# A change to a kernel

A Trainium2 kernel in Tile. Each change is traced through the code before it is run; then its result is given, and at the end why.

## The inputs

From the reference program:

~~~python
D_MODEL = 1024
BATCH = 1
SEQ = 1024
DEPTH = 1
RET_HEADS = 8
RET_DK = 64
RET_DV = 128
RET_CHUNK = 128
ROPE_BASE = 10000.0
SB_HEADS = 8
SB_DH = 64
SB_BLOCK = 128
PEER_HEADS = 8
N_KEYS = 128
N_EXPERTS = N_KEYS * N_KEYS
PEER_TOPK = 16
PEER_DKEY = 256
PEER_CHUNK = 128
EPS = 1e-6
RET_QK = RET_HEADS * RET_DK
RET_V = RET_HEADS * RET_DV
SB_W = SB_HEADS * SB_DH
IN_SIZES = (RET_QK, RET_QK, RET_V, RET_V, SB_W, SB_W, SB_W, D_MODEL, D_MODEL)
IN_WIDTH = sum(IN_SIZES)
kernel_name = 'hybrid_retention_stickbreak_peer'
_drawn_inputs = setup_inputs
def setup_inputs(seed: int = 0) -> dict:
    key = jax.random.key(seed)
    ks = jax.random.split(key, 17)
    f = jnp.float32
    nrm = lambda k, shape, s: jax.random.normal(k, shape, f) * s
    gain = lambda k, shape: 1.0 + 0.02 * jax.random.normal(k, shape, f)
    return {
        'x': jax.random.normal(ks[0], (BATCH, SEQ, D_MODEL), f),
        'norm_attn': gain(ks[1], (DEPTH, D_MODEL)),
        'w_in': nrm(ks[2], (DEPTH, D_MODEL, IN_WIDTH), D_MODEL ** -0.5),
        'ret_q_norm': gain(ks[3], (DEPTH, RET_DK)),
        'ret_k_norm': gain(ks[4], (DEPTH, RET_DK)),
        'ret_group_norm': gain(ks[5], (DEPTH, RET_V)),
        'sb_q_norm': gain(ks[6], (DEPTH, SB_DH)),
        'sb_k_norm': gain(ks[7], (DEPTH, SB_DH)),
        'w_branch_ret': nrm(ks[8], (DEPTH, RET_V, D_MODEL), RET_V ** -0.5),
        'w_branch_sb': nrm(ks[9], (DEPTH, SB_W, D_MODEL), SB_W ** -0.5),
        'w_out': nrm(ks[10], (DEPTH, D_MODEL, D_MODEL), D_MODEL ** -0.5),
        'norm_ffn': gain(ks[11], (DEPTH, D_MODEL)),
        'peer_w_q': nrm(ks[12], (DEPTH, D_MODEL, PEER_HEADS * PEER_DKEY), D_MODEL ** -0.5),
        'peer_sub_keys_1': nrm(ks[13], (DEPTH, N_KEYS, PEER_DKEY // 2), (PEER_DKEY // 2) ** -0.5),
        'peer_sub_keys_2': nrm(ks[14], (DEPTH, N_KEYS, PEER_DKEY // 2), (PEER_DKEY // 2) ** -0.5),
        'peer_u': nrm(ks[15], (DEPTH, N_EXPERTS, D_MODEL), D_MODEL ** -0.5),
        'peer_v': nrm(ks[16], (DEPTH, N_EXPERTS, D_MODEL), PEER_HEADS ** -0.5),
    }
def setup_inputs(seed=0):
    import zlib
    import numpy as np
    out = dict(_drawn_inputs(seed))
    spreads = {}
    factors = {'ret_q_norm': 3.516,
     'ret_k_norm': 11.625,
     'ret_group_norm': 10.359,
     'sb_q_norm': 22.538,
     'sb_k_norm': 25.818,
     'norm_ffn': 9.863}
    for name, (base, spread) in spreads.items():
        noise = np.random.default_rng([zlib.crc32(name.encode()), seed]).standard_normal(out[name].shape)
        drawn = base * np.exp(spread * noise) if base else spread * noise
        out[name] = __import__('jax').numpy.asarray(drawn.astype(out[name].dtype))
    for name, factor in factors.items():
        out[name] = (out[name] * factor).astype(out[name].dtype)
    return out
~~~

## The kernel

This version passes the check below.

~~~python
import math
from contextlib import ExitStack
import concourse.bass as bass
import concourse.tile as tile
from concourse import mybir
from concourse._compat import with_exitstack
F32 = mybir.dt.float32
F32R = mybir.dt.float32r
BF16 = mybir.dt.bfloat16
I32 = mybir.dt.int32
U32 = mybir.dt.uint32
AF = mybir.ActivationFunctionType
OP = mybir.AluOpType
AX = mybir.AxisListType
PSUM = bass.MemoryType.PSUM
DRAM = bass.MemoryType.DRAM
D = 1024
S = 1024
P = 128
KT = D // P
NB = S // P
H = 8
NKEY = 128
TOPK = 16
EPS = 1e-6
NCAND = [TOPK // (a + 1) for a in range(TOPK)]
OFFC = [sum(NCAND[:a]) for a in range(TOPK)]
NC_ALL = sum(NCAND)
PAIRS = [(a, a + 1, NCAND[a]) for a in range(8)] + [(8, 16, 1)]
C_RQ, C_RK, C_RV, C_RG, C_SQ, C_SK, C_SV, C_GA, C_GB = 0, 512, 1024, 2048, 3072, 3584, 4096, 4608, 5632
GROUPS = [(0, 3), (3, 6), (6, 8)]
FETCH = [0, 6, 7]
DENSE = [b for b in range(NB) if b not in FETCH]
def hpos(h):
    u = (h % 2) * 4 + h // 2
    return slice(u * P, (u + 1) * P)
TAIL = 28.0
GATES = 38.4
BEHIND = 40000
START, PACE = 100.0, 3.1
@with_exitstack
def layer(ctx: ExitStack, tc: tile.TileContext, a: dict, out: bass.AP, dbg=None, stop=None):
    nc = tc.nc
    V, A, G, T, DQ = nc.vector, nc.scalar, nc.gpsimd, nc.tensor, nc.sync
    dram = ctx.enter_context(tc.tile_pool(name="dram", bufs=1, space=DRAM))
    const = ctx.enter_context(tc.tile_pool(name="const", bufs=1))
    gat = ctx.enter_context(tc.tile_pool(name="gat", bufs=1))
    small = ctx.enter_context(tc.tile_pool(name="small", bufs=2))
    tl = ctx.enter_context(tc.tile_pool(name="tl", bufs=1))
    def load_const(pool, name, shape, dt=F32):
        t = pool.tile(shape, dt, name="c_" + name)
        DQ.dma_start(t, a[name])
        return t
    def row_bcast(pool, name, n):
        t = pool.tile([P, n], F32, name="b_" + name)
        DQ.dma_start(t, bass.AP(tensor=a[name].tensor, offset=a[name].offset, ap=[[0, P], [1, n]]))
        return t
    ident = load_const(const, "ident", [P, P])
    iota = load_const(const, "iota", [P, P])
    def per_block(name, shape):
        return [dram.tile(shape, F32, name=f"{name}{b}") for b in range(NB)]
    d_sq, d_sk, d_sv = (per_block(n, [P, 512]) for n in ("d_sq", "d_sk", "d_sv"))
    d_rq, d_rk = (per_block(n, [P, 512]) for n in ("d_rq", "d_rk"))
    d_rv, d_yn, d_x1, d_hn = (per_block(n, [P, D]) for n in ("d_rv", "d_yn", "d_x1", "d_hn"))
    d_sel = per_block("d_sel", [P, 3, P])
    ND = len(DENSE) * P
    d_hT = [[dram.tile([P, ND], F32, name=f"d_hT{u}_{k}") for k in range(KT)] for u in range(2)]
    d_G = dram.tile([P, P, ND], F32, name="d_G")
    ready = []
    g_idx = {b: gat.tile([P, P], I32, name=f"g_idx{b}") for b in FETCH}
    g_gate = {b: gat.tile([P, P], F32, name=f"g_gate{b}") for b in FETCH}
    SETS = {AF.Exp: "natural_log_exp_and_others", AF.Ln: "natural_log_exp_and_others",
            AF.Silu: "silu_and_others", AF.Sigmoid: "sigmoid_and_others",
            AF.Gelu_apprx_tanh: "gelu_apprx_tanh_and_others"}
    table = {"set": None, "load": None, "since": []}
    order = mybir.DependencyInfo(mybir.DependencyClass.NoSync, mybir.DependencyReason.DATA)
    def act(out, in_, func, **kw):
        s = SETS.get(func)
        if s is not None and s != table["set"]:
            load = A.preload_act_table_set(s)
            for n in table["since"]:
                tc.add_manual_dep(load.ins, n, order, reason="table")
            table.update(set=s, load=load.ins.name, since=[])
        i = A.activation(out=out, in_=in_, func=func, **kw)
        if s is not None:
            tc.add_manual_dep(i.ins, table["load"], order, reason="table")
            table["since"].append(i.ins.name)
        return i
    def rstd_of(ss, n, inv):
        m = small.tile([P, n], F32, name="rs_m")
        y = small.tile([P, n], F32, name="rs_y")
        t = small.tile([P, n], F32, name="rs_t")
        V.tensor_scalar(m, ss, inv, EPS, op0=OP.mult, op1=OP.add)
        act(out=t, in_=m, func=AF.Ln)
        act(out=y, in_=t, func=AF.Exp, scale=-0.5)
        for _ in range(2):
            V.tensor_tensor(t, y, y, op=OP.mult)
            V.tensor_tensor(t, t, m, op=OP.mult)
            V.tensor_scalar(t, t, -0.5, 1.5, op0=OP.mult, op1=OP.add)
            V.tensor_tensor(y, y, t, op=OP.mult)
        return y
    def mm3(o, l, r, start, stop):
        T.matmul(o, l[0], r[0], start=start, stop=False)
        T.matmul(o, l[0], r[1], start=False, stop=False)
        T.matmul(o, l[1], r[0], start=False, stop=stop)
    def mixed(*streams):
        had = [0.0] * len(streams)
        live = set(range(len(streams)))
        while live:
            i = min(live, key=lambda j: (had[j] / streams[j][1], j))
            try:
                c = next(streams[i][0])
            except StopIteration:
                live.discard(i)
                continue
            had[i] += c
            yield c
    def main():
        es = ExitStack()
        cb = es.enter_context(tc.tile_pool(name="cbase", bufs=1))
        hp = es.enter_context(tc.tile_pool(name="heap", bufs=1))
        ps = es.enter_context(tc.tile_pool(name="ps", bufs=1, space=PSUM))
        NW, NRAW, NB12, NT4, NK2 = 6, 4, 6, 8, 6
        def b12(shape, dt=F32, name="b12"):
            return hp.tile(shape, dt, name=name, tag="b12", bufs=NB12)
        def t4(shape, dt=F32, name="t4"):
            return hp.tile(shape, dt, name=name, tag="t4", bufs=NT4)
        def bank(tag="mm"):
            return ps.tile([P, 512], F32, name=tag, tag=tag, bufs={"mm": 2, "b": 3, "z": 2, "c": 1}[tag])
        s_gt = load_const(cb, "s_gt", [P, P])
        s_neg = load_const(cb, "s_neg", [P, P])
        dmask = load_const(cb, "dmask", [P, H, P])
        qdec = load_const(cb, "qdec", [P, 4, P])
        kdec = load_const(cb, "kdec", [P, H])
        cdec = load_const(cb, "cdec", [P, 4])
        g_attn = load_const(cb, "norm_attn", [P, KT])
        g_grp = load_const(cb, "ret_group_norm", [P, H])
        g_sq = load_const(cb, "sb_q_norm2", [P, 1])
        g_sk = load_const(cb, "sb_k_norm2", [P, 1])
        keys = (load_const(cb, "key1T", [P, NKEY]), load_const(cb, "key2T", [P, NKEY]))
        gq = row_bcast(cb, "ret_q_norm", 64)
        gk = row_bcast(cb, "ret_k_norm", 64)
        state = cb.tile([P, 4, P], F32, name="state")
        V.tensor_scalar(g_sq, g_sq, 0.125, None, op0=OP.mult)
        V.tensor_scalar(gk, gk, 0.125, None, op0=OP.mult)
        def split_w(src, kt):
            parts = []
            sv = src.rearrange("(k p) n -> p k n", p=P)
            for k0 in range(0, kt, 2):
                raw = hp.tile([P, 2, 256], F32, name="wraw", bufs=NRAW)
                hi = hp.tile([P, 2, 256], F32R, name="wh", bufs=NW)
                lo = hp.tile([P, 2, 256], F32R, name="wl", bufs=NW)
                DQ.dma_start(raw, sv[:, k0:k0 + 2])
                A.copy(hi, raw)
                (G if k0 % 4 else V).tensor_sub(lo, raw, hi)
                parts.append((hi, lo))
            return lambda k, c=slice(0, 256): tuple(t[:, k % 2, c] for t in parts[k // 2])
        def rms(rows, gain=None):
            nb = len(rows)
            ss = small.tile([P, nb], F32, name="n_ss")
            for i, x in enumerate(rows):
                sq = hp.tile([P, D], BF16, name="n_sq", tag="k2", bufs=NK2)
                act(out=sq, in_=x, func=AF.Square, accum_out=ss[:, i:i + 1])
            r = rstd_of(ss, nb, 1.0 / D)
            for i, x in enumerate(rows):
                if gain is None:
                    V.tensor_scalar(x, x, r[:, i:i + 1], None, op0=OP.mult)
                else:
                    V.scalar_tensor_tensor(x, x, r[:, i:i + 1], gain, op0=OP.mult, op1=OP.mult)
        def split_T(xs, gain, dst):
            n = len(xs) * P
            for k in range(KT):
                p = bank("b")
                for i, x in enumerate(xs):
                    T.transpose(p[:, i * P:(i + 1) * P], x[:, k * P:(k + 1) * P], ident)
                if gain is None:
                    A.copy(dst[0][:, k], p[:, :n])
                    V.tensor_tensor(dst[1][:, k], p[:, :n], dst[0][:, k], op=OP.subtract)
                else:
                    act(out=dst[0][:, k], in_=p[:, :n], func=AF.Copy, scale=gain[:, k:k + 1])
                    V.scalar_tensor_tensor(dst[1][:, k], p[:, :n], gain[:, k:k + 1], dst[0][:, k],
                                           op0=OP.mult, op1=OP.subtract)
        def rows_w(src, i, w):
            p = bank()[:, 0:256]
            c = slice(i * P, (i + 1) * P)
            for k in range(KT):
                mm3(p, (src[0][:, k, c], src[1][:, k, c]), w(k), k == 0, k == KT - 1)
            return p
        def cols_w(w, u, src, kt, p, n):
            c = slice(u * P, (u + 1) * P)
            for k in range(kt):
                mm3(p[:, :n], w(k, c), (src[0][:, k], src[1][:, k]), k == 0, k == kt - 1)
            return p
        def group(b0, b1):
            nb = b1 - b0
            nt = nb * P
            hl = lambda name, kt=KT: [b12([P, kt, nt], F32R, name=f"{name}{u}") for u in range(2)]
            rows = []
            for b in range(b0, b1):
                t = t4([P, D], name="x_in")
                DQ.dma_start(t, a["x"][b * P:(b + 1) * P])
                rows.append(t)
            xnT = hl("xnT")
            rms(rows)
            split_T(rows, g_attn, xnT)
            yield 5.0 * nb
            def rows_in(col, dst):
                for u in (0, 256):
                    w = split_w(a["w_in"][:, col + u:col + u + 256], KT)
                    for i in range(nb):
                        A.copy(dst[:, i, u:u + 256], rows_w(xnT, i, w))
            def qk(col, dst, gain=None):
                buf = b12([P, 2, nb, 8, 64], name="qk_buf")
                raw, sq = buf[:, 0], buf[:, 1]
                rr = raw.rearrange("p b h d -> p b (h d)")
                rows_in(col, rr)
                act(out=sq, in_=raw, func=AF.Square)
                ss = small.tile([P, nb * 8], F32, name="qk_ss")
                V.tensor_reduce(ss, sq.rearrange("p b h d -> p (b h) d"), axis=AX.X, op=OP.add)
                r = rstd_of(ss, nb * 8, 1.0 / 64)
                r3 = raw.rearrange("p b h d -> p (b h) d")
                V.tensor_tensor(r3, r3, r.unsqueeze(2).to_broadcast([P, nb * 8, 64]), op=OP.mult)
                if gain is None:
                    for i in range(nb):
                        DQ.dma_start(dst[b0 + i], rr[:, i])
                    return
                tab = t4([P, 4, nb, 64], name="rope")
                for u, n in enumerate(("cos", "sin")):
                    DQ.dma_start(tab[:, u], a[n][b0 * P:b1 * P].rearrange("(b p) d -> p b d", p=P))
                gb = gain.unsqueeze(1)
                V.tensor_tensor(tab[:, 2], tab[:, 0], gb.to_broadcast([P, nb, 64]), op=OP.mult)
                for lo, hi in ((0, 32), (32, 0)):
                    V.tensor_tensor(tab[:, 3, :, lo:lo + 32], tab[:, 1, :, lo:lo + 32],
                                    gb[:, :, hi:hi + 32].to_broadcast([P, nb, 32]), op=OP.mult)
                for i in range(nb):
                    cs, sn = (tab[:, 2 + u, i].unsqueeze(1).to_broadcast([P, 8, 64]) for u in range(2))
                    G.tensor_tensor(sq[:, i, :, 0:32], raw[:, i, :, 32:64], sn[:, :, 0:32], op=OP.mult)
                    G.tensor_tensor(sq[:, i, :, 32:64], raw[:, i, :, 0:32], sn[:, :, 32:64], op=OP.mult)
                    V.tensor_tensor(raw[:, i], raw[:, i], cs, op=OP.mult)
                    V.tensor_tensor(raw[:, i], raw[:, i], sq[:, i], op=OP.add)
                    DQ.dma_start(dst[b0 + i], rr[:, i])
            def vv(col, dst, c):
                raw = b12([P, nb, 512], name="vv")
                rows_in(col, raw)
                for i in range(nb):
                    DQ.dma_start(dst[b0 + i][:, c:c + 512], raw[:, i])
            for f in ((qk, C_SQ, d_sq), (qk, C_SK, d_sk), (vv, C_SV, d_sv, 0)):
                f[0](*f[1:])
                yield 5.2 * nb
            sbT = b12([P, 2, 4, nt], F32R, name="sbT")
            def stick():
                nk = b1
                for pr in range(4):
                    pc = slice(pr * P, (pr + 1) * P)
                    vp = t4([P, nk, P], name="vp")
                    for b in range(nk):
                        DQ.dma_start(vp[:, b], d_sv[b][:, pc])
                    kq = b12([P, 2 * nk * P + 4 * nt], F32R, name="kq")
                    kS = kq[:, 0:2 * nk * P].rearrange("p (h n) -> p h n", h=2)
                    qS = kq[:, 2 * nk * P:].rearrange("p (u h n) -> p u h n", u=2, h=2)
                    for hh in range(2):
                        hc = slice(pr * P + hh * 64, pr * P + hh * 64 + 64)
                        for src, nn, f0, isk in ((d_sk, nk, 0, True), (d_sq, nb, b0, False)):
                            for i0 in range(0, nn, 4):
                                n = min(4, nn - i0)
                                dup = hp.tile([P, 4, 2, 64], F32, name="dup", tag="k2", bufs=NK2)
                                for i in range(n):
                                    for r in range(2):
                                        DQ.dma_start(dup[:, i, r], src[f0 + i0 + i][:, hc])
                                p = bank("b")
                                for i in range(n):
                                    T.transpose(p[:, i * P:(i + 1) * P], dup[:, i].rearrange("p r d -> p (r d)"), ident)
                                c = slice(i0 * P, (i0 + n) * P)
                                pp = p[:, :n * P]
                                if isk:
                                    act(out=kS[:, hh, c], in_=pp, func=AF.Copy, scale=g_sk[:, 0:1])
                                    V.scalar_tensor_tensor(kS[64:, hh, c], pp[64:], g_sk[64:, 0:1], kS[64:, hh, c],
                                                           op0=OP.mult, op1=OP.subtract)
                                else:
                                    act(out=qS[:, 0, hh, c], in_=pp, func=AF.Copy, scale=g_sq[:, 0:1])
                                    V.scalar_tensor_tensor(qS[:, 1, hh, c], pp, g_sq[:, 0:1], qS[:, 0, hh, c],
                                                           op0=OP.mult, op1=OP.subtract)
                    yield 1.0
                    for i in range(nb):
                        b = b0 + i
                        wd = (b + 1) * P
                        dg = slice(b * P, wd)
                        ts = slice(i * P, (i + 1) * P)
                        wT = []
                        for hh in range(2):
                            zs = t4([P, D], name="zs")
                            l = t4([P, D], name="sl")
                            for c in range(0, wd, 512):
                                e = min(wd, c + 512)
                                z = bank("z")
                                T.matmul(z[:, :e - c], qS[:, 0, hh, ts], kS[:, hh, c:e], start=True, stop=False)
                                T.matmul(z[:, :e - c], qS[:, 1, hh, ts], kS[:, hh, c:e], start=False, stop=True)
                                A.copy(zs[:, c:e], z[:, :e - c])
                            zz, ll = zs[:, :wd], l[:, :wd]
                            act(out=ll, in_=zz, func=AF.Abs)
                            act(out=ll, in_=ll, func=AF.Exp, scale=-1.0)
                            act(out=ll, in_=ll, func=AF.Ln, bias=1.0)
                            V.scalar_tensor_tensor(ll, zz, 0.0, ll, op0=OP.max, op1=OP.add)
                            V.tensor_tensor(l[:, dg], l[:, dg], s_gt, op=OP.mult)
                            V.tensor_tensor_scan(ll[:, ::-1], ll[:, ::-1], ll[:, ::-1], 0.0, op0=OP.add, op1=OP.bypass)
                            V.tensor_tensor(ll, zz, ll, op=OP.subtract)
                            V.tensor_tensor(l[:, dg], l[:, dg], s_neg, op=OP.add)
                            act(out=ll, in_=ll, func=AF.Exp)
                            w = zs.rearrange("p (j t) -> p j t", t=P)
                            for j0 in range(0, b + 1, 4):
                                n = min(4, b + 1 - j0)
                                p = bank("b")
                                for j in range(n):
                                    T.transpose(p[:, j * P:(j + 1) * P], l[:, (j0 + j) * P:(j0 + j + 1) * P], ident)
                                A.copy(w[:, j0:j0 + n], p[:, :n * P].rearrange("p (j t) -> p j t", t=P))
                            wT.append(w)
                        o = bank("c")[:, :P]
                        for j in range(b + 1):
                            for hh in range(2):
                                r = slice(hh * 64, hh * 64 + 64)
                                T.matmul(o[r], vp[:, j, r], wT[hh][:, j], start=j == 0, stop=j == b)
                        A.copy(sbT[:, 0, pr, ts], o)
                        V.tensor_tensor(sbT[:, 1, pr, ts], o, sbT[:, 0, pr, ts], op=OP.subtract)
                        yield 2.0 + 0.3 * (b + 1)
            def other():
                for f in ((qk, C_RQ, d_rq, gq), (qk, C_RK, d_rk, gk), (vv, C_RV, d_rv, 0),
                          (vv, C_RV + 512, d_rv, 512)):
                    f[0](*f[1:])
                    yield 5.2 * nb
                for i in range(nb):
                    b = b0 + i
                    rqk = t4([P, 2, 512], name="rqk")
                    rv = t4([P, D], name="rv")
                    DQ.dma_start(rqk[:, 0], d_rq[b])
                    DQ.dma_start(rqk[:, 1], d_rk[b])
                    DQ.dma_start(rv, d_rv[b])
                    rkd = hp.tile([P, H, 64], F32, name="rkd", tag="k2", bufs=NK2)
                    G.tensor_tensor(rkd, rqk[:, 1].rearrange("p (h d) -> p h d", d=64),
                                    kdec.unsqueeze(2).to_broadcast([P, H, 64]), op=OP.mult)
                    rqT = hp.tile([P, 4, P], F32, name="rqT", tag="k2", bufs=NK2)
                    rkT = hp.tile([P, 4, P], F32, name="rkT", tag="k2", bufs=NK2)
                    qdT = hp.tile([P, 4, P], F32, name="qdT", tag="k2", bufs=NK2)
                    for u, dst in ((0, rqT), (1, rkT)):
                        p = bank("b")
                        for r in range(4):
                            T.transpose(p[:, r * P:(r + 1) * P], rqk[:, u, r * P:(r + 1) * P], ident)
                        pv = p.rearrange("p (r t) -> p r t", t=P)
                        A.copy(dst, pv)
                        if b and not u:
                            V.tensor_tensor(qdT, pv, qdec, op=OP.mult)
                    mv = small.tile([P, H, 2], F32, name="mv")
                    sT = []
                    for e in range(2):
                        r = slice(64 * e, 64 * e + 64)
                        sc = bank("z")
                        for u in range(4):
                            T.matmul(sc[:, u * P:(u + 1) * P], rkT[r, u], rqT[r, u], start=True, stop=True)
                        sT.append(hp.tile([P, 4, P], F32, name="sT", tag="k2", bufs=NK2))
                        V.tensor_tensor(sT[e], sc.rearrange("p (u t) -> p u t", t=P),
                                        dmask[:, 4 * e:4 * e + 4], op=OP.mult)
                    ys = []
                    for e in range(2):
                        r = slice(64 * e, 64 * e + 64)
                        y = bank("b")
                        ys.append(y)
                        for u in range(4):
                            h = 2 * u + e
                            yo = y[:, u * P:(u + 1) * P]
                            T.matmul(yo, sT[e][:, u], rv[:, h * P:(h + 1) * P], start=True, stop=not b)
                            if b:
                                T.matmul(yo, qdT[r, u], state[r, u], start=False, stop=True)
                            st = small.tile([P, 6], F32, name="bst", bufs=4)
                            V.bn_stats(st, yo)
                            V.bn_aggr(mv[:, h], st)
                    yn = t4([P, D], name="y_n")
                    var = small.tile([P, H], F32, name="var")
                    V.tensor_copy(var, mv[:, :, 1])
                    rs = rstd_of(var, H, 1.0)
                    for h in range(H):
                        V.tensor_scalar(yn[:, h * P:(h + 1) * P], ys[h % 2][:, (h // 2) * P:(h // 2 + 1) * P],
                                        mv[:, h, 0:1], rs[:, h:h + 1], op0=OP.subtract, op1=OP.mult)
                    DQ.dma_start(d_yn[b], yn)
                    if b < NB - 1:
                        kv = bank("c")
                        for h in range(H):
                            r = slice(64 * (h % 2), 64 * (h % 2) + 64)
                            T.matmul(kv[r, (h // 2) * P:(h // 2 + 1) * P], rkd[:, h], rv[:, h * P:(h + 1) * P],
                                     start=True, stop=True)
                        for r in range(4):
                            kvr = kv[:, r * P:(r + 1) * P]
                            if b == 0:
                                V.tensor_copy(state[:, r], kvr)
                            else:
                                V.scalar_tensor_tensor(state[:, r], state[:, r], cdec[:, r:r + 1], kvr,
                                                       op0=OP.mult, op1=OP.add)
                    yield 8.0
            yield from mixed((stick(), 4 * (1 + nb * (2.3 + 0.3 * b1))), (other(), nb * (4 * 5.2 + 8)))
            mixT = hl("mixT")
            def branch(wsrc, src, kt, gcol, more):
                for d in range(KT):
                    if d % 2 == 0:
                        wg = split_w(a["w_in"][:, gcol + d * P:gcol + d * P + 256], KT)
                        w = split_w(wsrc[:, d * P:d * P + 256], kt)
                    pg = cols_w(wg, d % 2, xnT, KT, bank(), nt)
                    sg = t4([P, nt], name="sig")
                    act(out=sg, in_=pg[:, :nt], func=AF.Sigmoid)
                    pb = cols_w(w, d % 2, src, kt, bank("z"), nt)
                    m0, m1 = (m[:, d] for m in mixT)
                    V.tensor_tensor(sg, sg, pb[:, :nt], op=OP.mult)
                    if more:
                        V.tensor_tensor(sg, sg, m0.bitcast(F32), op=OP.add)
                        V.tensor_tensor(sg, sg, m1.bitcast(F32), op=OP.add)
                    A.copy(m0, sg)
                    G.tensor_tensor(m1, sg, m0, op=OP.subtract)
                    yield 2.6 * nb if more else 1.95 * nb
            yield from branch(a["w_branch_sb"], (sbT[:, 0], sbT[:, 1]), 4, C_GB, False)
            retT = hl("retT")
            for h in range(H):
                if h % 2 == 0:
                    w = split_w(a["w_in"][:, C_RG + h * P:C_RG + h * P + 256], KT)
                    yn = t4([P, nb, 2, P], name="y_n2")
                    for i in range(nb):
                        DQ.dma_start(yn[:, i].rearrange("p h d -> p (h d)"), d_yn[b0 + i][:, h * P:h * P + 256])
                p = cols_w(w, h % 2, xnT, KT, bank(), nt)
                sl = t4([P, nt], name="silu")
                act(out=sl, in_=p[:, :nt], func=AF.Silu)
                pt = bank("b")
                for i in range(nb):
                    T.transpose(pt[:, i * P:(i + 1) * P], yn[:, i, h % 2], ident)
                V.scalar_tensor_tensor(sl, pt[:, :nt], g_grp[:, h:h + 1], sl, op0=OP.mult, op1=OP.mult)
                A.copy(retT[0][:, h], sl)
                G.tensor_tensor(retT[1][:, h], sl, retT[0][:, h], op=OP.subtract)
                yield 1.35 * nb
            yield from branch(a["w_branch_ret"], retT, 8, C_GA, True)
            xs = []
            for i in range(nb):
                t = t4([P, D], name="x_in2")
                DQ.dma_start(t, a["x"][(b0 + i) * P:(b0 + i + 1) * P])
                xs.append(t)
            for c in range(0, D, 256):
                w = split_w(a["w_out"][:, c:c + 256], KT)
                for i in range(nb):
                    V.tensor_tensor(xs[i][:, c:c + 256], xs[i][:, c:c + 256], rows_w(mixT, i, w), op=OP.add)
                yield 2.6 * nb
            for i, t in enumerate(xs):
                DQ.dma_start(d_x1[b0 + i], t)
            gf = t4([P, D], name="gf")
            DQ.dma_start(gf, bass.AP(tensor=a["norm_ffn"].tensor, offset=a["norm_ffn"].offset, ap=[[0, P], [1, D]]))
            rms(xs, gf)
            for i, t in enumerate(xs):
                DQ.dma_start(d_hn[b0 + i], t)
            if stop == "base":
                return
            hT = hl("hT")
            split_T(xs, None, hT)
            mine = [b for b in DENSE if b0 <= b < b1]
            if mine:
                at, n, fr = DENSE.index(mine[0]) * P, len(mine) * P, (mine[0] - b0) * P
                for u in range(2):
                    for k in range(KT):
                        DQ.dma_start(d_hT[u][k][:, at:at + n], hT[u][:, k, fr:fr + n].bitcast(F32))
            yield 3.0 * nb
            val = tl.tile([P, nb, 2, H, TOPK], F32, name="val")
            ind = tl.tile([P, nb, 2, H, TOPK], U32, name="ind")
            for q in range(2 * H):
                if q % 2 == 0:
                    w = split_w(a["peer_w_q"][:, q * P:q * P + 256], KT)
                qT = hp.tile([P, nt], F32, name="qT", tag="k2", bufs=NK2)
                A.copy(qT, cols_w(w, q % 2, hT, KT, bank(), nt)[:, :nt])
                p = bank("z")
                for i in range(nb):
                    T.matmul(p[:, i * P:(i + 1) * P], qT[:, i * P:(i + 1) * P], keys[q % 2], start=True, stop=True)
                for i in range(nb):
                    sc = p[:, i * P:(i + 1) * P]
                    v = val[:, i, q % 2, q // 2]
                    x = ind[:, i, q % 2, q // 2]
                    rest = small.tile([P, NKEY], F32, name="rest")
                    V.max(out=v[:, 0:8], in_=sc)
                    V.max_index(out=x[:, 0:8], in_max=v[:, 0:8], in_values=sc)
                    V.match_replace(out=rest, in_to_replace=v[:, 0:8], in_values=sc, imm_value=-3e38)
                    V.max(out=v[:, 8:16], in_=rest)
                    V.max_index(out=x[:, 8:16], in_max=v[:, 8:16], in_values=rest)
                yield 1.55 * nb
            def tail():
                indf = ind.bitcast(F32)
                V.tensor_copy(indf.rearrange("p b u h k -> p (b u h k)"), ind.rearrange("p b u h k -> p (b u h k)"))
                for i in range(nb):
                    b = b0 + i
                    cc = tl.tile([P, 2, H, NC_ALL], F32, name="cand")
                    cs, ci = cc[:, 0], cc[:, 1]
                    v1, v2 = val[:, i, 0], val[:, i, 1]
                    x1, x2 = indf[:, i, 0], indf[:, i, 1]
                    for k0, k1, n in PAIRS:
                        o = slice(OFFC[k0], OFFC[k0] + n * (k1 - k0))
                        if k1 - k0 == 1:
                            e = (v1[:, :, k0:k1].to_broadcast([P, H, n]), v2[:, :, 0:n])
                            f = (x1[:, :, k0:k1].to_broadcast([P, H, n]), x2[:, :, 0:n])
                        else:
                            e = (v1[:, :, k0:k1], v2[:, :, 0:1].to_broadcast([P, H, k1 - k0]))
                            f = (x1[:, :, k0:k1], x2[:, :, 0:1].to_broadcast([P, H, k1 - k0]))
                        V.tensor_tensor(cs[:, :, o], e[0], e[1], op=OP.add)
                        V.scalar_tensor_tensor(ci[:, :, o], f[0], float(NKEY), f[1], op0=OP.mult, op1=OP.add)
                    ts = small.tile([P, H, TOPK], F32, name="ts", bufs=1)
                    pos = small.tile([P, H, TOPK], U32, name="pos", bufs=1)
                    for h in range(H):
                        rest = small.tile([P, NC_ALL], F32, name="rest2")
                        V.max(out=ts[:, h, 0:8], in_=cs[:, h])
                        V.max_index(out=pos[:, h, 0:8], in_max=ts[:, h, 0:8], in_values=cs[:, h])
                        V.match_replace(out=rest, in_to_replace=ts[:, h, 0:8], in_values=cs[:, h], imm_value=-3e38)
                        V.max(out=ts[:, h, 8:16], in_=rest)
                        V.max_index(out=pos[:, h, 8:16], in_max=ts[:, h, 8:16], in_values=rest)
                    gt = small.tile([P, H, TOPK], F32, name="gt", bufs=1)
                    sm = small.tile([P, H], F32, name="sm")
                    V.tensor_tensor(gt, ts, ts[:, :, 0:1].to_broadcast([P, H, TOPK]), op=OP.subtract)
                    A.activation(out=gt, in_=gt, func=AF.Exp)
                    V.tensor_reduce(sm, gt, axis=AX.X, op=OP.add)
                    V.reciprocal(sm, sm)
                    gg = g_gate[b] if b in FETCH else gt.rearrange("p h k -> p (h k)")
                    V.tensor_tensor(gg.rearrange("p (h k) -> p h k", k=TOPK), gt,
                                    sm.unsqueeze(2).to_broadcast([P, H, TOPK]), op=OP.mult)
                    posf = small.tile([P, H, TOPK], F32, name="posf", bufs=1)
                    V.tensor_copy(posf, pos)
                    idx = small.tile([P, H, TOPK], F32, name="idx", bufs=1)
                    yield 10.0
                    for h in range(H):
                        for k in range(TOPK):
                            eq = small.tile([P, NC_ALL], F32, name="eq", bufs=4)
                            V.scalar_tensor_tensor(eq, iota[:, 0:NC_ALL], posf[:, h, k:k + 1], ci[:, h],
                                                   op0=OP.is_equal, op1=OP.mult, accum_out=idx[:, h, k:k + 1])
                        if h % 2:
                            yield 4.0
                    if b in FETCH:
                        V.tensor_copy(g_idx[b], idx.rearrange("p h k -> p (h k)"))
                        ready.append(b)
                        yield 2.0
                        continue
                    ii = small.tile([P, 2, P], I32, name="ii", bufs=1)
                    V.tensor_copy(ii[:, 0], idx.rearrange("p h k -> p (h k)"))
                    V.tensor_single_scalar(ii[:, 1], ii[:, 0], NKEY - 1, op=OP.bitwise_and)
                    V.tensor_single_scalar(ii[:, 0], ii[:, 0], 7, op=OP.logical_shift_right)
                    jf = small.tile([P, 2, P], F32, name="jf", bufs=1)
                    V.tensor_copy(jf, ii)
                    p = bank("b")
                    T.transpose(p[:, 0:P], jf[:, 0], ident)
                    T.transpose(p[:, P:2 * P], jf[:, 1], ident)
                    T.transpose(p[:, 2 * P:3 * P], gg, ident)
                    sl = small.tile([P, 3, P], F32, name="sl3", bufs=1)
                    A.copy(sl, p[:, 0:3 * P].rearrange("p (u t) -> p u t", t=P))
                    DQ.dma_start(d_sel[b], sl)
                    yield 2.0
            tails.append(tail())
        def hot(blocks, tb, stage_of, bank_of, sel_of, o1_of, o2_of):
            for b in blocks:
                sel = sel_of()
                DQ.dma_start(sel, d_sel[b])
                for s0 in range(0, P, tb):
                    stage = stage_of()
                    for t0 in range(s0, s0 + tb, 8):
                        o2 = o2_of()
                        if t0 // 8 % 2:
                            for u in range(8):
                                act(out=o2[:, u], in_=iota, func=AF.Abs, scale=-1.0, bias=sel[:, 1, t0 + u:t0 + u + 1])
                            act(out=o2, in_=o2, func=AF.Relu, scale=-1.0, bias=1.0)
                        else:
                            V.tensor_tensor(o2, iota.unsqueeze(1).to_broadcast([P, 8, P]),
                                            sel[:, 1, t0:t0 + 8].unsqueeze(2).to_broadcast([P, 8, P]), op=OP.is_equal)
                        for h0 in (0, 4):
                            p = bank_of()
                            o1 = o1_of()
                            for u in range(4):
                                t = t0 + h0 + u
                                V.tensor_scalar(o1[:, u], iota, sel[:, 0, t:t + 1], sel[:, 2, t:t + 1],
                                                op0=OP.is_equal, op1=OP.mult)
                                T.matmul(p[:, u * P:(u + 1) * P], o2[:, h0 + u], o1[:, u], start=True, stop=True)
                            A.copy(stage[:, :, t0 - s0 + h0:t0 - s0 + h0 + 4], p.rearrange("p (u i) -> p i u", i=P))
                        yield 2.4
                    at = DENSE.index(b) * P + s0
                    DQ.dma_start(d_G[:, :, at:at + tb].rearrange("i j t -> j i t"), stage)
        def early_hot(b0, b1):
            return hot([b for b in DENSE if b0 <= b < b1], 16,
                       lambda: hp.tile([P, P, 16], F32, name="stage", bufs=1), lambda: bank("b"),
                       lambda: hp.tile([P, 3, P], F32, name="sel"),
                       lambda: hp.tile([P, 4, P], F32, name="o1", tag="k2", bufs=NK2),
                       lambda: hp.tile([P, 8, P], F32, name="o2"))
        tails = []
        side = fetch(FETCH[:1], hp, 2)
        for gi, (b0, b1) in enumerate(GROUPS):
            streams = [(group(b0, b1), 149.0 * (b1 - b0))]
            if gi:
                k0, k1 = GROUPS[gi - 1]
                def behind(t):
                    yield from t
                    if stop is None:
                        yield from early_hot(k0, k1)
                nd = len([b for b in DENSE if k0 <= b < k1])
                streams.append((behind(tails.pop()), TAIL * (k1 - k0) + GATES * nd))
            for cost in mixed(*streams):
                if FETCH[0] in ready and stop is None:
                    with tc.high_priority(offset=-BEHIND):
                        next(side, None)
        if tails:
            for _ in tails.pop():
                pass
        if stop is None:
            with tc.high_priority(offset=-BEHIND):
                for _ in side:
                    pass
        es.close()
        if stop in ("base", "route"):
            return
        with ExitStack() as g:
            kp = g.enter_context(tc.tile_pool(name="dk", bufs=1))
            nbd = len(DENSE)
            CH = 4
            TH = ND // 2 if ND > 512 else ND
            hT = [kp.tile([P, KT, ND], F32R, name=f"dhT{u}") for u in range(2)]
            for k in range(KT):
                for u in range(2):
                    DQ.dma_start(hT[u][:, k].bitcast(F32), d_hT[u][k])
            y = kp.tile([P, nbd, D], F32, name="y")
            for b in range(nbd):
                DQ.dma_start(y[:, b], d_x1[DENSE[b]])
            up = g.enter_context(tc.tile_pool(name="du", bufs=2))
            ps = g.enter_context(tc.tile_pool(name="dps", bufs=2, space=PSUM))
            g.enter_context(tc.manual_schedule(engines={mybir.EngineType.Pool, mybir.EngineType.DVE,
                                                        mybir.EngineType.Activation}))
            side = fetch(FETCH[1:], up, 4)
            due = -START
            def pace(cost):
                nonlocal due
                due += cost
                while due > 0:
                    due -= PACE
                    next(side, None)
            def split(name, src, bufs):
                raw = up.tile([P, D], F32, name="raw", bufs=3)
                hi = up.tile([P, D], F32R, name=name + "h", bufs=bufs)
                lo = up.tile([P, D], F32R, name=name + "l", bufs=bufs)
                DQ.dma_start(raw, src)
                A.copy(hi, raw)
                G.tensor_sub(lo, raw, hi)
                return hi, lo
            def split_u(c):
                hi, lo = split("u", a["peer_uT"][c].rearrange("p k e -> p (k e)"), 2)
                return [t.rearrange("p (k e) -> p k e", e=P) for t in (hi, lo)]
            def products(u):
                p = ps.tile([P, 1024], F32, name="h")
                for k in range(KT):
                    for j, t0 in enumerate(range(0, ND, TH)):
                        mm3(p[:, j * 512:j * 512 + TH], (u[0][:, k], u[1][:, k]),
                            (hT[0][:, k, t0:t0 + TH], hT[1][:, k, t0:t0 + TH]), k == 0, k == KT - 1)
                return p
            def gated(c, p):
                gg = up.tile([P, ND], F32, name="gg")
                DQ.dma_start(gg, d_G[c])
                ga = up.tile([P, ND], F32, name="ga", bufs=1)
                ah = up.tile([P, ND], F32R, name="ah", bufs=CH + 1)
                al = up.tile([P, ND], F32R, name="al", bufs=CH + 1)
                for j, t0 in enumerate(range(0, ND, TH)):
                    act(out=ga[:, t0:t0 + TH], in_=p[:, j * 512:j * 512 + TH], func=AF.Gelu_apprx_tanh)
                V.tensor_tensor(ga, ga, gg, op=OP.mult)
                A.copy(ah, ga)
                V.tensor_tensor(al, ga, ah, op=OP.subtract)
                return ah, al
            def outs(parts):
                for b in range(nbd):
                    bs = slice(b * P, (b + 1) * P)
                    for f in range(2):
                        p = ps.tile([P, 512], F32, name="yo", bufs=4)
                        ds = slice(f * 512, f * 512 + 512)
                        for u, ((ah, al), (vh, vl)) in enumerate(parts):
                            mm3(p, (ah[:, bs], al[:, bs]), (vh[:, ds], vl[:, ds]), u == 0, u == len(parts) - 1)
                        V.tensor_tensor(y[:, b, ds], y[:, b, ds], p, op=OP.add)
                        pace(0.65 * len(parts))
            parts, last = [], None
            u = split_u(0)
            for c in range(NKEY + 1):
                if c < NKEY:
                    v = split("v", a["peer_v"][c * P:(c + 1) * P], CH + 1)
                    un = split_u(c + 1) if c + 1 < NKEY else None
                    p = products(u)
                    u = un
                if last is not None:
                    parts.append((gated(c - 1, last[0]), last[1]))
                last = (p, v)
                pace(1.4 * nbd)
                if len(parts) == CH:
                    outs(parts)
                    parts = []
            for b in range(nbd):
                DQ.dma_start(out[DENSE[b] * P:(DENSE[b] + 1) * P], y[:, b])
            for _ in side:
                pass
    def fetch(blocks, pool, bufs):
        todo = [(b, u, s) for b in blocks for u in range(2) for s in range(P)]
        rows = []
        def load():
            if not todo:
                return
            b, u, s = todo.pop(0)
            t = pool.tile([P, D], F32, name="row", bufs=bufs)
            G.indirect_dma_start(out=t, out_offset=None, in_=a["peer_v" if u else "peer_u"],
                                 in_offset=bass.IndirectOffsetOnAxis(ap=g_idx[b][:, s:s + 1], axis=0))
            rows.append(t)
        for b in blocks:
            x = gat.tile([P, D], F32, name="g_hn", tag="g_x")
            DQ.dma_start(x, d_hn[b])
            h = gat.tile([P, P], F32, name="g_h")
            for s in range(P):
                while len(rows) < bufs and todo:
                    load()
                t = rows.pop(0)
                V.scalar_tensor_tensor(t, t, 1.0, x, op0=OP.mult, op1=OP.mult, accum_out=h[:, s:s + 1])
                yield
            u = gat.tile([P, P], F32, name="g_u")
            V.tensor_tensor(u, h, h, op=OP.mult)
            V.tensor_scalar(u, u, 0.044715, 1.0, op0=OP.mult, op1=OP.add)
            V.tensor_tensor(u, u, h, op=OP.mult)
            V.tensor_scalar(u, u, -50.0, None, op0=OP.max)
            A.activation(out=u, in_=u, func=AF.Exp, scale=-2.0 * 0.7978845608028654)
            V.tensor_scalar(u, u, 1.0, None, op0=OP.add)
            V.reciprocal(u, u)
            V.tensor_tensor(h, h, u, op=OP.mult)
            V.tensor_tensor(h, h, g_gate[b], op=OP.mult)
            acc = gat.tile([P, D], F32, name="g_acc", tag="g_x")
            DQ.dma_start(acc, d_x1[b])
            for s in range(P):
                while len(rows) < bufs and todo:
                    load()
                t = rows.pop(0)
                V.scalar_tensor_tensor(acc, t, h[:, s:s + 1], acc, op0=OP.mult, op1=OP.add)
                yield
            DQ.dma_start(out[b * P:(b + 1) * P], acc)
    main()
    if dbg:
        for nm, t in (("d_sq", d_sq), ("d_sk", d_sk), ("d_sv", d_sv), ("d_rq", d_rq), ("d_rk", d_rk), ("d_rv", d_rv),
                      ("x1", d_x1), ("hn", d_hn)):
            for b in range(NB):
                if nm in dbg:
                    DQ.dma_start(dbg[nm][b * P:(b + 1) * P], t[b])
def host_arrays(inp):
    import numpy as np
    f = np.float32
    c = np.ascontiguousarray
    r = {}
    r["x"] = inp["x"][0]
    r["w_in"] = inp["w_in"][0]
    for n in ("w_branch_ret", "w_branch_sb", "w_out", "peer_w_q"):
        r[n] = inp[n][0]
    r["norm_attn"] = c(inp["norm_attn"][0].reshape(KT, P).T)
    r["norm_ffn"] = inp["norm_ffn"][0]
    r["ret_group_norm"] = c(inp["ret_group_norm"][0].reshape(H, P).T)
    for n in ("sb_q_norm", "sb_k_norm"):
        r[n + "2"] = c(np.concatenate([inp[n][0], inp[n][0]]).reshape(P, 1))
    for n in ("ret_q_norm", "ret_k_norm"):
        r[n] = inp[n][0]
    r["key1T"] = c(inp["peer_sub_keys_1"][0].T)
    r["key2T"] = c(inp["peer_sub_keys_2"][0].T)
    r["peer_uT"] = c(inp["peer_u"][0].reshape(NKEY, P, KT, P).transpose(0, 3, 2, 1))
    r["peer_u"] = inp["peer_u"][0]
    r["peer_v"] = inp["peer_v"][0]
    i = np.arange(P)
    r["ident"] = np.eye(P, dtype=f)
    r["s_gt"] = (i[:, None] > i[None, :]).astype(f)
    r["iota"] = c(np.broadcast_to(i.astype(f), (P, P)))
    r["s_neg"] = np.where(i[:, None] > i[None, :], 0, -1e30).astype(f)
    lg = np.log1p(-np.exp2(-5.0 - np.arange(H)))
    df = i[None, :] - i[:, None]
    dm = np.where(df[:, None] >= 0, np.exp(lg[None, :, None] * np.maximum(df, 0)[:, None]), 0)
    r["dmask"] = c(dm[:, [0, 2, 4, 6, 1, 3, 5, 7]].astype(f))
    qd = np.exp(lg[:, None] * (i + 1.0)[None])
    r["qdec"] = c(np.repeat(qd.reshape(4, 2, P).transpose(1, 0, 2), 64, axis=0).astype(f))
    r["kdec"] = c(np.exp(lg[None, :] * (P - 1.0 - i)[:, None]).astype(f))
    r["cdec"] = c(np.repeat(np.exp(lg * P).reshape(4, 2).T, 64, axis=0).astype(f))
    fr = (10000.0 ** (-np.arange(32, dtype=f) / f(32))).astype(f)
    ang = (np.arange(S, dtype=f)[:, None] * fr[None]).astype(np.float64)
    co, si = np.cos(ang), np.sin(ang)
    r["cos"] = c(np.concatenate([co, co], 1).astype(f))
    r["sin"] = c(np.concatenate([-si, si], 1).astype(f))
    return r
def kernel(**inputs):
    import numpy as np
    import concourse.bacc as bacc
    from concourse.bass_utils import run_bass_kernel_spmd
    nc = bacc.Bacc("TRN2", target_bir_lowering=False, num_devices=1)
    arrays, aps = {}, {}
    for name, v in host_arrays(inputs).items():
        v = np.ascontiguousarray(v)
        arrays["in_" + name] = v
        aps[name] = nc.dram_tensor("in_" + name, v.shape, mybir.dt.from_np(v.dtype), kind="ExternalInput").ap()
    out = nc.dram_tensor("out_dram", (S, D), F32, kind="ExternalOutput").ap()
    with tile.TileContext(nc) as tc:
        layer(tc, aps, out)
    r = run_bass_kernel_spmd(nc, [arrays], core_ids=[0])
    return r.results[0]["out_dram"].reshape(1, S, D)
~~~

## The check

Each version is built for the chip and then run in the instruction-level simulator with its race detector on. The run must end, and the outputs must be finite and agree with the reference within bounds. A version can fail by a data race, a semaphore race, a deadlock, NaN or inf, wrong values, a read of memory that it has not written, or a refusal by the build. The simulator fills memory that was never written with NaN and refuses most reads of bytes that still belong to an earlier tile. Tile gives a tile its slot at its first write; tiles of one tag take their slots in the order in which the code first writes them, while other ready work may be reordered; a deadlock over slots is found when the kernel is built.

## Change 1, to the kernel above

~~~diff
--- before.py
+++ after.py
@@ -36,7 +36,7 @@
     return slice(u * P, (u + 1) * P)
 TAIL = 28.0
 GATES = 38.4
-BEHIND = 40000
+FETCHES = [110, 146]
 START, PACE = 100.0, 3.1
 @with_exitstack
 def layer(ctx: ExitStack, tc: tile.TileContext, a: dict, out: bass.AP, dbg=None, stop=None):
@@ -584,6 +584,11 @@
                        lambda: hp.tile([P, 8, P], F32, name="o2"))
         tails = []
         side = fetch(FETCH[:1], hp, 2)
+        def steps(n):
+            for _ in range(n):
+                if FETCH[0] in ready:
+                    next(side, None)
+                yield 1.0
         for gi, (b0, b1) in enumerate(GROUPS):
             streams = [(group(b0, b1), 149.0 * (b1 - b0))]
             if gi:
@@ -594,17 +599,15 @@
                         yield from early_hot(k0, k1)
                 nd = len([b for b in DENSE if k0 <= b < k1])
                 streams.append((behind(tails.pop()), TAIL * (k1 - k0) + GATES * nd))
-            for cost in mixed(*streams):
-                if FETCH[0] in ready and stop is None:
-                    with tc.high_priority(offset=-BEHIND):
-                        next(side, None)
+                if stop is None:
+                    streams.append((steps(FETCHES[gi - 1]), FETCHES[gi - 1]))
+            for _ in mixed(*streams):
+                pass
         if tails:
             for _ in tails.pop():
                 pass
-        if stop is None:
-            with tc.high_priority(offset=-BEHIND):
-                for _ in side:
-                    pass
+        for _ in side if stop is None else ():
+            pass
         es.close()
         if stop in ("base", "route"):
             return
~~~

### Trace

1. The diff, hunk by hunk.
- Hunk 1: `BEHIND` goes; `FETCHES = [110, 146]` is added.
- Hunk 2: a new generator `steps(n)` advances `side` once per trip when `FETCH[0] in ready`. It touches tags `row` (pool `hp`, 2 slots), `g_x`, `g_h`, `g_u` (pool `gat`, 1 slot each), `g_idx[0]`, `g_gate[0]`, `d_hn[0]`, `d_x1[0]` and `out[0:128]`.
- Hunk 3: `steps` becomes a third stream of `mixed` for `gi` 1 and 2. The advance per yield and both `tc.high_priority(offset=-BEHIND)` blocks go; the final drain of `side` stays, at ordinary priority.

2. Names and counts. Both uses of `BEHIND` lie in removed lines. `FETCHES[gi - 1]` sits under `if gi:`, so the indices are 0 and 1. `stop` is None in `kernel`. `fetch([0], hp, 2)` yields `P` times in each of two loops, 256 in all, and 110 + 146 = 256. After the last yield the line `DQ.dma_start(out[b * P:(b + 1) * P], acc)` remains, and only a 257th advance traces it. `for _ in side if stop is None else ():` parses as a loop over `side` and supplies that advance, before `es.close()` ends `hp`.

3. When does `ready` hold block 0? `ready.append(b)` follows `V.tensor_copy(g_idx[b], ...)` in the tail of group 0, which runs at `gi` = 1. The stream totals there are 447, 28·3 + 38.4·2 = 160.8 and 110. Calls of `behind` yield 10, 4, 4, 4, 4 and then 2; the sixth call appends. It is chosen with `had` = 26, a fraction of 0.1617. `steps` is chosen while `had`/110 is the smallest fraction: 17/110 = 0.155 is below, 18/110 = 0.164 is above. So 18 trips pass without an advance and 92 advance `side`. At `gi` = 2 all 146 advance it, giving 238. The drain traces the other 18 steps and the store. The disagreement with 256 costs nothing, since the drain has no count.

4. Who writes the bytes that the fetch reads? At the first advance `DQ.dma_start(x, d_hn[b])` reads `d_hn[0]`, written by `DQ.dma_start(d_hn[b0 + i], t)` at `gi` = 0. `d_x1[0]` was written a few lines earlier in that group. `load()` reads `g_idx[0][:, s:s + 1]`, whose write precedes the append. `g_gate[0]` is written through `gg` before `yield 10.0`. Every writer is traced before its reader, and the guard in `steps` is the line that ensures it for `g_idx[0]`.

5. The `row` slots by hand. Advance 1 loads rows (u=0, s=0) and (0, 1), pops the first and reduces it into `h[:, 0:1]`. Advance 2 loads (0, 2), which needs the slot of (0, 0); its only reader was traced in advance 1. Advance 128 loads (1, 0) and consumes (0, 127), so (1, 0) holds one slot across the change of phase. Advance 129 traces the gelu, the `acc` load, the load of (1, 1) into the slot freed by (0, 127), and consumes (1, 0). Advance 255 loads (1, 127), and advance 256 finds `todo` empty and consumes it. One row is held between advances and one slot is always free or about to be. `row` is named nowhere else in `hp`.

6. Can `g_x` with one slot close a cycle? `acc` takes the slot of `x` at `DQ.dma_start(acc, d_x1[b])`. The last reader of `x` is advance 128, which depends on row (0, 127), `g_idx[0]` and `x` only. The held row (1, 0) waits for `acc`, but `acc` waits for no row of phase two. The fetch uses no `small`, `k2`, `t4`, `b12` or PSUM tag, and no instruction of `group`, `tail` or `hot` reads a fetch tile. Each slot or data wait of this fetch therefore points at an instruction traced earlier, and no instruction of `group`, `tail` or `hot` waits on a fetch slot. The removed priority blocks carried no wait; the dependencies come from tile accesses.

7. Does the third stream move `group` against `behind`? `mixed` takes the minimum of `(had[j] / total, j)`. The comparison between streams 0 and 1 uses only their own `had` values, so their relative order is that of the two-stream run. This matters for `val`, `ind` and the shared `k2` tag: their trace order is untouched. Only the scheduler's priority of the fetch work differs.

8. The activation table. The fetch holds one ScalarE instruction, `A.activation(out=u, in_=u, func=AF.Exp, ...)`, outside `act`, with no edge to a table load. Advance 129 is trip 37 of `gi` = 2, chosen at `had` = 36, a fraction of 0.247 of 146. The group total is 298, so that is a cost near 73.5. The group yields 10 and 3 × 10.4 = 41.2 before `mixed((stick(), ...), (other(), ...))`, which yields 41.6 + 16 from `other` and 4 × (1 + 4.1 + 4.4) = 38 from `stick`, ending at 136.8. The Exp is traced inside that stretch, where `act` uses Exp and Ln and the tracked set is `natural_log_exp_and_others`. `early_hot` adds only Abs and Relu, absent from `SETS`.

9. Could the Exp slip past the Sigmoid load? That load is traced some 63 cost units later, in `branch`, with edges to every name in `table["since"]`, which includes the remaining Exps of `stick`. The fetch Exp needs only advances 1 to 128 and four VectorE instructions, now no longer pushed 40000 places back. A slip is unlikely but not barred by an edge. The Trainium skill, "ScalarE: Activation LUTs", warns that a function missing from the active set gives a wrong result without a fault, and states that a compiler pass normally places a load before each activation that needs one. How that pass treats `preload_act_table_set` is not in the printed lines.

10. Engine neighbours. The fetch VectorE instructions now sit among `stick` instructions such as the one on `kS[64:, hh, c]`, whose inputs all start at partition 64; the fetch operands all start at partition 0, so neither has two SBUF inputs in different quadrants. `h[:, s:s + 1]` accumulations and the later read `V.tensor_tensor(u, h, h, ...)` touch one tile and are tracked as read after write. No operand, dtype or tile is new, so space and arithmetic stay the same. `out[0:128]` is disjoint from the rows of `DENSE` and of blocks 6 and 7.

11. Weighing. No certain fault was found. The possible ones are a stray Exp under another table set, and a slot deadlock from the new priorities, which steps 5 to 7 leave without a cycle. The riskiest moved access is the gather's read of `g_idx[0]`, closed by `if FETCH[0] in ready:`; the shortfall of 18 steps is closed by the final loop over `side`. The version should pass.

Verdict before the run: it passes the check (chance of passing: 88 in 100).

### Result

The version passed the check.

## Why change 1 passed

A near version read memory that it had not written, or went out of bounds:

~~~text
RuntimeError: Attempt to read data for sbuf tensor g_idx0_170 (id: 8) accessed memory that's uninitialized
~~~

From that version to this one:

~~~diff
--- before.py
+++ after.py
@@ -587,6 +587,6 @@
         def steps(n):
             for _ in range(n):
-                if next(side, 1):
-                    return
+                if FETCH[0] in ready:
+                    next(side, None)
                 yield 1.0
         for gi, (b0, b1) in enumerate(GROUPS):
~~~

The change takes the advance of `side` out of the guarded loop and gives it to `steps`, which `mixed` calls first at `had` = 0 in the pass `gi` = 1. The first advance runs `load()`, whose gather reads `g_idx[b][:, s:s + 1]` for block 0. The only writer of `g_idx0` is `V.tensor_copy(g_idx[b], ...)` in the tail of group 0, traced in the sixth call of `behind`, just before `ready.append(b)`.

The rule comes from the code and the message: Tile orders a read of a tile behind the writes of that tile traced before it, so a read traced ahead of its writer gets no wait for that writer. `if FETCH[0] in ready:` holds the advance back. It idles 18 trips, 92 + 146 = 238 advance, and `for _ in side if stop is None else ():` traces the last 18 steps and the store.

The near version has `if next(side, 1):` with no guard. Its first trip traces the gather after one call of `behind`, five calls before the write, and the message names that tile: `g_idx0_170`, uninitialized. The message does not name the reader, but the gathers in `load()` are the only readers of `g_idx[0]` in the code. The passing kernel had the same test of `ready` around its advance. On a chip such a gather would take stale bytes as row indices (not run).

The trace in hindsight. Step 4 decided it, with step 3's count: the guard in `steps` puts the write of `g_idx[0]` ahead of the gather, and the final loop makes up the 18 missing steps. Step 9 rested on unprinted behaviour, the handling of `preload_act_table_set`, and its "A slip is unlikely" was a guess. The result settles that the build found no slot deadlock under the new priorities and that the simulated values agree with the reference. It does not settle which table set is active for the fetch's Exp on a chip (not run).

To carry over. When a change moves the calls that advance a side generator into another interleaved stream, find each tile that the generator reads and check that its writer is traced before the advance that reads it. Then count the trips that a guard idles and check that a later drain traces the remainder.
